# A change to a kernel

A Trainium2 kernel in raw Bass. Each change is traced through the code before it is run; then its result is given, and at the end why.

## The inputs

From the reference program:

~~~python
D_MODEL = 1024
BATCH = 1
SEQ = 512
DEPTH = 1
CHUNK = 64
D_MIX = D_MODEL
D_POOL = D_MIX // 2
D_LRU = D_MIX - D_POOL
POOL_WINDOWS = (2, 4, 8, 16)
POOL_GROUPS = len(POOL_WINDOWS)
POOL_GW = D_POOL // POOL_GROUPS
LRU_HEADS = 8
LRU_HD = D_LRU // LRU_HEADS
CONV_W = 4
LRU_C = 8.0
PEER_HEADS = 8
PEER_NKEYS = 128
PEER_N = PEER_NKEYS * PEER_NKEYS
PEER_DKEY = 256
PEER_TOPK = 16
PEER_BLOCK = 128
LN_EPS = 1e-5
ALPHA = (2.0 * DEPTH) ** 0.25
BETA = (8.0 * DEPTH) ** -0.25
kernel_name = "hybrid_pool_rglru_peer_deepnorm_adaln"
_drawn_inputs = setup_inputs
def setup_inputs(seed: int = 0) -> dict:
    key = jax.random.key(seed)
    ks = jax.random.split(key, 32)
    f32 = jnp.float32
    D = D_MODEL
    L = DEPTH
    def nrm(k, shape, s):
        return jax.random.normal(k, shape, f32) * s
    gate_slots = jnp.repeat(jnp.array([0.0, 0.0, 1.0, 0.0, 0.0, 1.0], f32), D)
    a_c = jax.random.uniform(ks[15], (L, D_LRU), f32, 0.9, 0.999)
    a0 = a_c ** (1.0 / LRU_C)
    return {
        "x": nrm(ks[0], (BATCH, SEQ, D), 1.0),
        "c": nrm(ks[1], (BATCH, D), 1.0),
        "ln0_g": 1.0 + nrm(ks[2], (D,), 0.02),
        "ln0_b": nrm(ks[3], (D,), 0.02),
        "ada_w": nrm(ks[4], (L, D, 6 * D), 0.2 * D ** -0.5),
        "ada_b": gate_slots + nrm(ks[5], (L, 6 * D), 0.02),
        "w_in": nrm(ks[6], (L, D, D_POOL + 2 * D_LRU), D ** -0.5),
        "pool_w": nrm(ks[7], (L, POOL_GROUPS, POOL_GW, POOL_GW), POOL_GW ** -0.5),
        "pool_scale": 1.0 + nrm(ks[8], (L, D_POOL), 0.02),
        "conv_w": nrm(ks[9], (L, CONV_W, 1, D_LRU), CONV_W ** -0.5),
        "conv_b": nrm(ks[10], (L, D_LRU), 0.02),
        "lru_wa": nrm(ks[11], (L, LRU_HEADS, LRU_HD, LRU_HD), LRU_HD ** -0.5),
        "lru_ba": nrm(ks[12], (L, LRU_HEADS, LRU_HD), 0.02),
        "lru_wx": nrm(ks[13], (L, LRU_HEADS, LRU_HD, LRU_HD), LRU_HD ** -0.5),
        "lru_bx": nrm(ks[14], (L, LRU_HEADS, LRU_HD), 0.02),
        "lru_lambda": jnp.log(a0) - jnp.log1p(-a0),
        "w_out": nrm(ks[16], (L, D_MIX, D), BETA * D_MIX ** -0.5),
        "ln1_g": 1.0 + nrm(ks[17], (L, D), 0.02),
        "ln1_b": nrm(ks[18], (L, D), 0.02),
        "peer_wq": nrm(ks[19], (L, D, PEER_HEADS * PEER_DKEY), D ** -0.5),
        "peer_k1": nrm(ks[20], (L, PEER_NKEYS, PEER_DKEY // 2), (PEER_DKEY // 2) ** -0.5),
        "peer_k2": nrm(ks[21], (L, PEER_NKEYS, PEER_DKEY // 2), (PEER_DKEY // 2) ** -0.5),
        "peer_u": nrm(ks[22], (L, PEER_N, D), D ** -0.5),
        "peer_v": nrm(ks[23], (L, PEER_N, D), BETA),
        "ln2_g": 1.0 + nrm(ks[24], (L, D), 0.02),
        "ln2_b": nrm(ks[25], (L, D), 0.02),
    }
def setup_inputs(seed=0):
    import zlib
    import numpy as np
    out = dict(_drawn_inputs(seed))
    spreads = {}
    factors = {'lru_ba': 19.445, 'lru_bx': 5.725, 'ln2_g': 8.167, 'ln2_b': 8.021, 'pool_scale': 2.791}
    for name, (base, spread) in spreads.items():
        noise = np.random.default_rng([zlib.crc32(name.encode()), seed]).standard_normal(out[name].shape)
        drawn = base * np.exp(spread * noise) if base else spread * noise
        out[name] = __import__('jax').numpy.asarray(drawn.astype(out[name].dtype))
    for name, factor in factors.items():
        out[name] = (out[name] * factor).astype(out[name].dtype)
    return out
~~~

## The kernel

This version passes the check below. Parts that the changes do not touch are left out, as marked.

~~~python
from contextlib import ExitStack
import concourse.bass as bass
from concourse import mybir
from concourse.alu_op_type import AluOpType as ALU
F32 = mybir.dt.float32
F32R = mybir.dt.float32r
F16 = mybir.dt.float16
U32 = mybir.dt.uint32
I32 = mybir.dt.int32
ACT = mybir.ActivationFunctionType
AX = mybir.AxisListType
P = 128
D = 1024
KD = D // P
S = 512
TB = S // P
DENSE = TB - 1
SD = DENSE * P
# ... lines 19 to 23 left out
H = 8
DK = 256
NK = 128
K = 16
PICKS = H * K
CHUNK_C = 512
# ... lines 30 to 33 left out
    (("wq", 0), 0), (("wq", 1), 3), (("wq", 2), 1), (("wq", 3), 2))
BY_VECTOR = (6, 6, 6, 5)
NSPLIT = len(BY_VECTOR)
MOD_UPPER = 64
# ... lines 38 to 44 stand in the diff
LN_EPS = 1e-5
ALPHA = 2.0 ** 0.25
LRU_C = 8.0
DROPPED = -3.0e38
PAD_P = max(WINDOWS)
PAD_C = 4
NT = NK
GT = 2
RT = 2 * GT
OUTS = 2 * DENSE
NGROUP = NT // GT
PER = 4
# ... lines 57 to 65 stand in the diff
STEPS = DENSE * 2 * 4
BATCH = PAIRS * TOK
# ... lines 68 to 74 stand in the diff
_n = 0
for _name, _w in (("c", 8), ("ada_b", 48), ("ln0_g", 8), ("ln0_b", 8), ("ln1_g", 8), ("ln1_b", 8),
                  ("pool_scale", 4), ("conv_b", 4), ("lru_ba", 4), ("lru_bx", 4), ("lam", 4),
                  ("conv_w", 16)):
# ... lines 79 to 81 left out
ROWS = ("ln0_g", "ln0_b", "ln1_g", "ln1_b", "ln2_g", "ln2_b", "gate1_b", "gate2_b")
FIN_PARTS = ((slice(0, D),),) * (DENSE - 1) + ((slice(0, D // 2), slice(D // 2, D)),) + ((slice(0, D),),)
BANKS_X = (2, 3, 4, 5, 6)
BANKS_R = (4, 5, 6, 2, 4, 5, 6, 4)
# ... lines 86 to 97 stand in the diff
AT_EXP = T_TURN - 2
AT_TURN = KD - 2
C_ID, C_IOTA, C_ONE, C_MEAN, C_EPS, C_CNT = 0, P, 2 * P, 3 * P, 3 * P + 1, 3 * P + 2
NCONST = C_CNT + NG * PAD_P
class Chain:
    def __init__(self, eng, sem, reg=None, per=0):
        self.eng, self.sem, self.reg, self.per, self.n = eng, sem, reg, per, 0
    def link(self, ins):
        ins.then_inc(self.sem, 1)
        self.n += 1
        self.eng.wait_ge(self.sem, self.n if self.reg is None else self.reg * self.per + self.n)
def build(nc, x, cols, rows, consts, ada_w, w_in, w_out, wq, pool_w, wa, wx, k1t, k2t, ut, u, v, out):
    ctx = ExitStack()
    with ctx:
        def sb(name, shape, dt=F32):
            return ctx.enter_context(nc.sbuf_tensor(name, shape, dt))
        def sem(name):
            return ctx.enter_context(nc.semaphore(name))
        gates = nc.dram_tensor("gates_dram", [NT // 2, P, NST, 2 * STAGE_T], F32, kind="Internal").ap()
        x_dram = nc.dram_tensor("x_between_dram", [TB, P, D], F32, kind="Internal").ap()
        early = nc.dram_tensor("early_dram", [T_EARLY, P, SD], F32, kind="Internal").ap()
        bank = [ctx.enter_context(nc.psum_tensor(f"bank{i}", [P, 512], F32)) for i in range(8)]
        row_g = sb("row_g", [P, D])
        row_b = sb("row_b", [P, D])
        row_gate = sb("row_gate", [P, D])
# ... lines 123 to 134 left out
        before = ExitStack()
        ARENA = 23552
        wbuf = before.enter_context(nc.sbuf_tensor("wbuf", [P, SLOTS * KD * CHUNK_C], F32))
        arena = before.enter_context(nc.sbuf_tensor("arena", [P, ARENA], F32))
# ... lines 139 to 143 left out
        v_raw = sb("v_raw", [P, RT, D])
        first_rows = sb("first_rows", [P, 2, D])
        gate_in = sb("gate_in", [P, 2, NST, 2, STAGE_T])
# ... lines 147 to 158 left out
        w_raw = sb("w_raw", [P, 2 * GT, SD])
# ... lines 160 to 163 left out
        ones = cst[:, C_ONE:C_ONE + P]
# ... lines 165 to 176 left out
        def carve(spec):
            at, got = 0, []
# ... lines 179 to 201 left out
        part = arena[:, ARENA - 2 * CHUNK_C:].rearrange("p (b n) -> p b n", b=2)
# ... lines 203 to 227 left out
        def last_v(j):
            return tuple(t[:, 4 * j:4 * j + 4, :].rearrange("p (m k) n -> p m (k n)", m=2) for t in (h_hi, h_lo))
        def last_w(j):
            return tuple(t.rearrange("p g k e -> p (g k e)")[:, 2 * j * SD:2 * (j + 1) * SD]
                         .rearrange("p (m n) -> p m n", m=2) for t in (u_hi, u_lo))
        s_x = [sem(f"x_landed{n}") for n in range(TB)]
        s_piece = [sem(f"piece_landed{n}") for n in range(SLOTS)]
        s_u = [sem(f"u_landed{n}") for n in range(RT)]
        s_v = [sem(f"v_pair_landed{n}") for n in range(2)]
        s_g = [sem(f"gate_pair_landed{n}") for n in range(2)]
        s_early = [sem(f"early_landed{n}") for n in range(2)]
        s_spill = [sem(f"early_stored{n}") for n in range(GT)]
        s_cst, s_col, s_rows, s_gatew, s_keys, s_out = (
# ... lines 241 to 246 stand in the diff
         s_poolev, s_conv, s_gmm, s_sig, s_absl, s_expl, s_decay, s_a, s_th, s_bsq, s_sqrt,
         s_lru, s_part, s_gatein, s_rowg, s_ymm, s_yres, s_x0mul, s_x0) = (
            sem(n) for n in (
# ... lines 250 to 255 left out
        (s_hmean, s_centre, s_qmm, s_qev, s_smm, s_sev, s_routed, s_e1e2, s_qsd,
         s_shift, s_exp, s_wt, s_hot, s_scmm, s_scev) = (
            sem(n) for n in (
# ... lines 259 to 262 left out
        s_hhi, s_hlo, s_uhi, s_ulo, s_vhi, s_vlo, s_whi, s_wlo, s_keyof = (
            sem(n) for n in ("h_hi_ready", "h_lo_ready", "u_hi_ready", "u_lo_ready", "v_hi_ready", "v_lo_ready",
                             "weighted_hi_ready", "weighted_lo_ready", "key_table_ready"))
        s_amm, s_act, s_w, s_vmm, s_acc, s_zacc, s_fsd, s_frs = (
            sem(n) for n in ("expert_summed", "expert_gelu", "expert_weighted", "value_summed", "value_added",
                             "picked_zeroed", "final_sd_ready", "final_times_gain"))
        s_fin = [sem(f"output{n}_ready") for n in range(TB)]
        s_wthi, s_wtlo = sem("weights_hi_ready"), sem("weights_lo_ready")
        s_onehot = sem("index_onehots_ready")
        s_first = sem("first_weights_landed")
        s_ada3 = sem("half_of_last_scale_landed")
        s_vg = sem("last_values_gated")
        s_xs, s_xb, s_xl = sem("residual_stored"), sem("residual_back"), sem("last_residual_back")
        s_rows_of = [sem(f"picked_rows_landed{n}") for n in range(NBUF)]
        s_pick, s_used, s_hnmm, s_hnat, s_dotg, s_pickg = (
            sem(n) for n in ("picks_ready", "picked_rows_used", "natural_h_summed", "natural_h_ready", "dots_gelu",
                             "picks_weighted"))
        s_evict = sem("closing_bank_read")
        s_cv, s_cl, s_cs, s_cg, s_cf, s_ff = (sem(n) for n in ("vector_step", "route_step", "softmax_step",
# ... lines 282 to 305 left out
        def weights(n):
# ... lines 307 to 309 left out
            at = (h % 2) * DK + half * P
# ... lines 311 to 316 left out
        def _(sp):
# ... lines 318 to 334 left out
            def load_u(i, c):
                tile = i * RT + (c + RT)
                sp.wait_ge(s_ulo, i * RT + (c + 1))
                sp.dma_start(u_raw[:, c % RT:c % RT + 1], ut[bass.ds(tile, 1)]
                             .rearrange("a p k n -> p a k n")).then_inc(s_u[c % RT], 16)
            def store_early(i, c):
                tile = i * RT + c
                sp.wait_ge(s_act, i * RT + (c + 1))
                sp.dma_start(early[bass.ds(tile, 1)].rearrange("a p n -> p a n"),
                             gelu_out[:, c % GT:c % GT + 1, :]).then_inc(s_spill[c % GT], 16)
# ... lines 345 to 347 left out
            with sp.Fori(0, X_STORE) as i:
                for s in range(RT):
                    load_u(i, s)
                    store_early(i, s)
            sp.wait_ge(s_x0, 2 * TB)
            sp.dma_start(x_dram.rearrange("t p d -> p t d"), xt[:, :, :]).then_inc(s_xs, 16)
            with sp.Fori(X_STORE, T_RANK // RT) as i:
                for s in range(RT):
                    load_u(i, s)
# ... lines 357 to 373 stand in the diff
            def load_gates(i, c):
                sp.dma_start(gate_in[:, c % 2:c % 2 + 1].rearrange("p a b j t -> p a (b j t)"),
                             gates[bass.ds(i * PER + c, 1)].rearrange("a p b n -> p a (b n)")
                             ).then_inc(s_g[c % 2], 16)
# ... lines 378 to 403 stand in the diff
                if late:
                    load_u(i, T_EARLY + c)
                sp.wait_ge(s_vlo, i * PER + (c + 1))
                load_v(i, c + 2)
                sp.wait_ge(s_w, i * PER + (c + 1))
                load_gates(i, c + 2)
                sp.wait_ge(s_wlo, i * PER + (c + 1))
                load_early(i, c + 2)
            for c in range(PER):
                load_pair(0, c)
            with sp.Fori(1, LOOPS) as i:
                for c in range(PER):
                    load_pair(i, c)
            for c in range(CLOSE):
                load_pair(LOOPS, c, False)
            sp.wait_ge(s_used, 2 * PICKS)
            sp.dma_start(x_last, x_dram[XB]).then_inc(s_xl, 16)
            sp.wait_ge(s_ulo, NT)
            sp.dma_start(x_back[:, 0:DENSE, :], x_dram[0:DENSE].rearrange("t p d -> p t d")).then_inc(s_xb, 16)
# ... lines 423 to 428 left out
            sp.wait_ge(s_out, 16 * sum(len(parts) for parts in FIN_PARTS))
        @block.gpsimd
        def _(pool):
# ... lines 432 to 435 left out
            def load_gate_bias(name):
                r = ROWS.index(name)
                pool.dma_start(row_gate[:, :], rows[r:r + 1, :].to_broadcast([P, D])).then_inc(s_gatein, 16)
            for buf in (zp[:, :, 0:PAD_P], pa[:, :, 0:PAD_P], pb[:, :, 0:PAD_P], zx[:, :, 0:PAD_C], wab, wxb):
                pool.memset(buf, 0.0).then_inc(s_zero, 1)
            def affine(n):
# ... lines 442 to 447 left out
                else:
                    pool.wait_ge(s_x0mul, tb + 1)
                    pool.tensor_tensor(xt[:, tb, :], xt[:, tb, :], row_b[:, :], ALU.add).then_inc(s_x0, 1)
# ... lines 451 to 486 left out
            def split_u(i, c):
                pool.wait_ge(s_uhi, i * RT + (c + 1))
                pool.tensor_tensor(u_lo[:, c % GT], u_raw[:, c % RT], u_hi[:, c % GT].bitcast(F32), ALU.subtract
                                   ).then_inc(s_ulo, 1)
            split_u(0, 0)
            split_u(0, 1)
            pool.wait_ge(s_wtlo, NZ + 2 * H)
            for n in range(2 * TB):
                split_u(0, GT + n)
                affine(n)
            with pool.Fori(2 * TB // RT, T_RANK // RT - 1) as i:
                for s in range(RT):
                    split_u(i, GT + s)
            for n in range(T_RANK - RT, T_RANK - 2):
                split_u(0, GT + n)
            pool.wait_ge(s_x0, 2 * TB)
            load_rows("ln2_g", "ln2_b")
            def fetch(n):
                of, k = (u, v_rows)[n // PICKS], n % PICKS
                if n >= NBUF:
                    pool.wait_ge(s_used, n - NBUF + 1)
                pool.indirect_dma_start(row_buf(n), None, of, bass.IndirectOffsetOnAxis(ap=pick_at[:, k:k + 1], axis=0)
                                        ).then_inc(s_rows_of[n % NBUF], 16)
# ... lines 510 to 515 stand in the diff
            for n in range(2, 2 * PICKS):
                fetch(n)
        @block.scalar
        def _(act):
# ... lines 520 to 525 left out
            def root_of_variance(nth, tb):
                act.wait_ge(s_aggr, TB * nth + tb + 1)
# ... lines 528 to 647 left out
            def hi_u(i, c):
                act.wait_ge(s_u[c % RT], i * 16 + 16 * (c // RT + 1))
                if c >= GT or not isinstance(i, int):
                    act.wait_ge(s_amm, i * RT + (c - (GT - 1)))
# ... lines 652 to 662 stand in the diff
            queries(0, 0, 0, True)
            queries(0, 1, 1, True)
            scores(0)
            for h in range(2, H):
# ... lines 667 to 669 left out
            hi_u(0, 0)
            hi_u(0, 1)
            scores(H - 2)
            rank_tiles(0, GT)
            scores(H - 1)
            rank_tiles(GT, AT_VAR)
# ... lines 676 to 679 left out
            rank_tiles(AT_EXP, T_TURN - 1)
            for n, (dst, scale) in enumerate(((i1T, 1.0), (i2T, 1.0), (wT[:, 0:2 * P], GATE_UP),
                                              (wT[:, 2 * P:SD], GATE_UP))):
                act.wait_ge(s_scmm, n + 1)
                src_at = (slice(0, SD), slice(0, SD), slice(0, 2 * P), slice(2 * P, SD))[n]
# ... lines 685 to 687 left out
                act.activation(dst[:, 0:SD // BATCH] if n < 2 else dst, made, ACT.Copy, scale=scale).then_inc(s_scev, 1)
            early_gelu(0, T_TURN - 1, BANKS_RANK)
            for n in range(T_TURN, T_RANK):
                early_gelu(0, n, BANKS_SCATTER)
            for step in range(STEPS):
                b = step // 4 % 2
                if step % 4 == 0:
                    act.wait_ge(s_stage[b], 16 * (step // 8 + 1))
                for q in range(4):
                    act.wait_ge(s_scmm, 4 + step * 4 + q + 1)
                    at = step % 4 * 16 + 4 * q
# ... lines 699 to 711 stand in the diff
                if c >= 2 or not isinstance(i, int) or i > 0:
                    act.wait_ge(s_wlo, i * PER + (c - 1))
                act.activation(w_raw[:, c % 2 * 2 + 1, :], bank[BANKS_SCATTER[c % 2]][:, 0:SD], ACT.Gelu_apprx_tanh
                               ).then_inc(s_act, 1)
            def hi_w(i, c):
                act.wait_ge(s_w, i * PER + (c + 1))
                if c >= 2 or not isinstance(i, int) or i > 0:
                    act.wait_ge(s_vmm, i * PER + (c - 1))
                act.activation(w_hi[:, c % 2], w_raw[:, c % 2 * 2:c % 2 * 2 + 2, :], ACT.Copy).then_inc(s_whi, 1)
            def prepare(i, c):
                hi_v(i, c + 1)
                late_gelu(i, c + 1)
                hi_u(i, T_EARLY + c + 3)
                hi_w(i, c + 1)
            for n in range(T_STORE):
                early_gelu(0, T_RANK + T_SCATTER + n, BANKS_SCATTER)
                if n == AT_NATURAL + 1:
                    act.wait_ge(s_part, 11)
# ... lines 730 to 739 stand in the diff
            for c in range(PER):
                prepare(0, c)
            with act.Fori(1, AT_GELU) as i:
                for c in range(PER):
                    prepare(i, c)
            act.wait_ge(s_used, PICKS)
            act.activation(pick_g[:, :], dots[:, :], ACT.Gelu_apprx_tanh).then_inc(s_dotg, 1)
            with act.Fori(AT_GELU, LOOPS) as i:
                for c in range(PER):
                    prepare(i, c)
            prepare(LOOPS, 0)
            late_gelu(LOOPS, 2)
            late_gelu(LOOPS, 3)
            act.wait_ge(s_ff, 1)
            act.activation(sd[:, XB:XB + 1], mv[:, XB, 1:2], ACT.Sqrt, bias=eps).then_inc(s_fsd, 1)
            act.wait_ge(s_amm, NT)
            for j in range(CLOSE):
                act.wait_ge(s_vg, j + 1)
                act.activation(last_v(j)[0], v_raw[:, 2 * j:2 * j + 2, :], ACT.Copy).then_inc(s_vhi, 1)
            for j in range(CLOSE):
                act.wait_ge(s_w, NGROUP - CLOSE + j + 1)
                act.activation(last_w(j)[0], w_raw[:, 2 * j:2 * j + 2, :], ACT.Copy).then_inc(s_whi, 1)
# ... lines 762 to 765 left out
        def _(pe):
            def modulation(j):
                pe.wait_ge(s_part, j + 1)
                if j in GATE_PIECES:
                    mm = pe.matmul(bank[GATE_BANKS[j]][:, :], ones, part[:, j % 2, :], start=True, stop=True)
                else:
                    at = 4 * j + (MOD_UPPER if j < NSPLIT else 0)
                    for m in range(4):
                        mm = pe.matmul(bank[7][:, at + m:at + m + 1], part[:, j % 2, m * P:(m + 1) * P],
                                       ones[:, 0:1], start=True, stop=True)
                mm.then_inc(s_modmm, 1)
# ... lines 777 to 843 left out
            pe.wait_ge(s_rowg, 2)
# ... lines 845 to 918 left out
            def scores(par, h, first, var_at):
# ... lines 920 to 922 left out
                for tb in range(TB):
                    for half in range(2):
                        at = (tb % 2) * DK + half * NK
# ... lines 926 to 946 left out
            def expert_inputs(i, c, b, free, chunks=range(KD)):
                if 0 in chunks:
                    pe.wait_ge(s_ulo, i * RT + (c + 1))
                    if free is not None:
                        pe.wait_ge(s_act, free)
                for k in chunks:
                    mm = thrice(bank[b][:, 0:SD], k, KD, ((u_hi[:, c % GT, k, :], u_lo[:, c % GT, k, :]),
                                                          (h_hi[:, k, 0:SD], h_lo[:, k, 0:SD])))
                if KD - 1 in chunks:
                    mm.then_inc(s_amm, 1)
# ... lines 957 to 969 left out
            for n, (m, blocks) in enumerate(((e1, range(DENSE)), (e2, range(DENSE)), (wt, range(2)),
                                             (wt, range(2, DENSE)))):
                if n == 1:
                    pe.wait_ge(s_act, T_TURN - 1)
# ... lines 974 to 976 left out
            def scatter(step):
                for q in range(4):
                    n, b = step * 2 + q // 2, (step * 2 + q // 2) % BUFS
                    pe.wait_ge(s_hot, n + 1)
                    pe.wait_ge(s_scev, step * 4 + q + 1)
                    for t in range(4):
                        pair, at = divmod(4 * (q % 2) + t, TOK)
                        pe.matmul(bank[q][:, t * P:(t + 1) * P], onehot[b][:, 1, pair, :, at],
                                  gate[b][:, 0, pair, :, at], start=True, stop=False)
                        mm = pe.matmul(bank[q][:, t * P:(t + 1) * P], onehot[b][:, 1, pair, :, at],
                                       gate[b][:, 1, pair, :, at], start=False, stop=True)
                    mm.then_inc(s_scmm, 1)
            expert_inputs(0, T_TURN - 1, BANKS_RANK[(T_TURN - 1) % GT], None, range(AT_TURN, KD))
            for c in range(T_TURN, T_RANK):
# ... lines 991 to 999 stand in the diff
                    pe.wait_ge(s_scev, 4 + SD // 4)
                    for k in range(KD):
                        at = bank[2 + k // 4][:, k % 4 * P:(k % 4 + 1) * P]
                        pe.matmul(at, h_hi[:, k, SD:].bitcast(F32), ident, start=True, stop=False)
# ... lines 1004 to 1012 stand in the diff
                o = 2 * (t.start // P) + half
                return thrice(bank[o][:, :], 0 if first else 1, 2 if last else 3, ((wh[:, t], wl[:, t]), (vh[:, d], vl[:, d])))
            def pair_of(q, j):
                return tuple(of[:, q, j, 0:SD] for of in (w_hi, w_lo)), tuple(of[:, q, j, :] for of in (v_hi, v_lo))
            def pair(i, c):
                expert_inputs(i, T_EARLY + c + 1, BANKS_SCATTER[(c + 1) % 2], i * RT + (T_EARLY + c))
                pe.wait_ge(s_wlo, i * PER + (c + 1))
                pe.wait_ge(s_vlo, i * PER + (c + 1))
                for t in range(DENSE):
                    for half in range(2):
                        for j in range(2):
                            w_of, v_of = pair_of(c % 2, j)
                            mm = values(w_of, v_of, t, half, isinstance(i, int) and i + c + j == 0, False)
# ... lines 1026 to 1035 stand in the diff
                expert_inputs(0, T_EARLY + c, BANKS_SCATTER[c % 2], T_EARLY + c - 1)
            pe.wait_ge(s_wlo, NGROUP - CLOSE)
            pe.wait_ge(s_vlo, NGROUP - CLOSE)
            for o in range(OUTS):
# ... lines 1040 to 1054 left out
        def _(ve):
# ... lines 1056 to 1062 left out
            def normalise(nth, tb):
                ve.wait_ge(s_sd, TB * nth + tb + 1)
                link(ve.reciprocal(rstd[:, tb:tb + 1], sd[:, tb:tb + 1]))
                ve.wait_ge(s_aggr, TB * nth + tb + 1)
                ve.tensor_scalar(xt[:, tb, :], xt[:, tb, :], mv[:, tb, 0:1], rstd[:, tb:tb + 1],
                                 ALU.subtract, ALU.mult).then_inc(s_ln, 1)
            def partial_modulation(j, chunks=range(KD)):
                if 0 in chunks:
                    if j == NSPLIT - 1:
                        ve.wait_ge(s_ada3, 16)
                    elif j < GATE_PIECES[2]:
                        wait_piece(ve, "ada", j)
                    else:
                        ve.wait_ge(s_late[j - GATE_PIECES[2]], 16)
                    if j >= 2:
                        ve.wait_ge(s_modmm, j - 1)
                src_of = piece("ada", j) if j < GATE_PIECES[2] else late_ada[j - GATE_PIECES[2]]
                end = BY_VECTOR[j] if j < NSPLIT else KD
                for k in chunks:
                    if j == NSPLIT - 1 and k == KD // 2:
                        wait_piece(ve, "ada", j)
                    if k == 0:
                        link(ve.tensor_scalar(part[:, j % 2, :], src_of[:, k, :], silu_c[:, k:k + 1],
                                              None, ALU.mult))
                        continue
                    last = ve.scalar_tensor_tensor(out=part[:, j % 2, :], in0=src_of[:, k, :],
                                                   scalar=silu_c[:, k:k + 1], in1=part[:, j % 2, :],
                                                   op0=ALU.mult, op1=ALU.add)
                    if k < end - 1:
# ... lines 1092 to 1101 stand in the diff
            def read_mod(a, b, pieces):
                ve.wait_ge(s_modmm, pieces)
                o = COLS["ada_b"][0]
                link(ve.tensor_tensor(mod[:, a:b], bank[7][:, a:b], col[:, o + a:o + b], ALU.add))
            def scales(shift, scale, g, b, out_scale, out_bias):
                ve.scalar_tensor_tensor(out=out_scale, in0=mod[:, scale:scale + 8], scalar=1.0, in1=vec(g),
                                        op0=ALU.add, op1=ALU.mult)
                link(ve.scalar_tensor_tensor(out=out_bias, in0=mod[:, scale:scale + 8], scalar=1.0, in1=vec(b),
                                             op0=ALU.add, op1=ALU.mult))
                ve.tensor_tensor(out_bias, out_bias, mod[:, shift:shift + 8], ALU.add).then_inc(s_sc, 1)
            def low_input(stage_of, banks, scale, bias, chunks=range(KD)):
                base = KD * stage_of
                ve.wait_ge(s_sc, stage_of + 1)
                for k in chunks:
                    full = h_full[:, k % 4, :]
                    ve.wait_ge(s_hhi, base + k + 1)
                    if k % 2 == 0:
                        if base + k >= 4:
                            ve.wait_ge(s_hlo, base + k - 3)
                        ve.tensor_scalar(full, bank[banks[k % len(banks)]][:, :], scale[:, k:k + 1],
                                         bias[:, k:k + 1], ALU.mult, ALU.add).then_inc(s_hfull_v, 1)
# ... lines 1123 to 1170 left out
            def convolve(channels):
                for t in range(CONV_W - 1):
                    for c in channels:
# ... lines 1174 to 1177 left out
                        last = ve.scalar_tensor_tensor(out=xc[:, c, :], in0=shifted, scalar=vec("conv_w", 4 * t + c),
                                                       in1=xc[:, c, :], op0=ALU.mult, op1=ALU.add)
# ... lines 1180 to 1185 left out
            low_weights_of(4)
            partial_modulation(5)
            convolve((0, 1))
# ... lines 1189 to 1195 stand in the diff
                ve.wait_ge(s_sig, 2 * c + 2)
                last = ve.tensor_tensor(xc[:, c, :], gi[:, c, :], xc[:, c, :], ALU.mult)
            link(last)
# ... lines 1199 to 1203 left out
            for c in range(4):
                ve.wait_ge(s_th, c + 1)
                ve.scalar_tensor_tensor(out=gi[:, c, :], in0=gi[:, c, :], scalar=1.0, in1=gr[:, c, :],
                                        op0=ALU.add, op1=ALU.mult).then_inc(s_bsq, 1)
            ve.wait_ge(s_zev, 8)
            bufs = (zp, pa, pb, pa, pb)
            def window_sums(n):
                a, b, w = bufs[n], bufs[n + 1], WINDOWS[n]
                link(ve.tensor_tensor(b[:, n:, PAD_P:], a[:, n:, PAD_P:], a[:, n:, PAD_P - w // 2:PAD_P - w // 2 + S],
                                      ALU.add))
# ... lines 1214 to 1242 left out
            def affine(tb):
# ... lines 1244 to 1247 left out
                ve.tensor_tensor(xt[:, tb, :], xt[:, tb, :], row_b[:, :], ALU.add).then_inc(s_x0, 1)
# ... lines 1249 to 1259 left out
            def last_residual():
                tb = TB - 1
                ve.wait_ge(s_x0, tb + 1)
                for half in range(2):
# ... lines 1264 to 1266 left out
                    ve.tensor_tensor(y_gated[:, n % 4, :], bank[n % Y_BANKS][:, :],
                                     row_gate[:, half * 512:(half + 1) * 512], ALU.mult).then_inc(s_yres, 1)
# ... lines 1269 to 1281 left out
            def residual(tb):
                ve.wait_ge(s_x0, tb + 1)
                for half in range(2):
                    n = 2 * tb + half
                    ve.wait_ge(s_ymm, n + 1)
                    ve.tensor_tensor(y_gated[:, n % 4, :], bank[n % Y_BANKS][:, :],
                                     row_gate[:, half * 512:(half + 1) * 512], ALU.mult).then_inc(s_yres, 1)
# ... lines 1289 to 1296 left out
            ve.wait_ge(s_rowg, 2)
# ... lines 1298 to 1331 left out
            step = Chain(ve, s_cl).link
            def route(h):
# ... lines 1334 to 1363 left out
                ve.tensor_reduce(e2[:, :, h * K:(h + 1) * K], eb, AX.X, ALU.add).then_inc(s_e1e2, 1)
# ... lines 1365 to 1390 left out
            ve.wait_ge(s_scev, 4)
            for b in range(2):
                ve.sem_inc(s_stage[b], 16)
# ... lines 1394 to 1400 left out
            def split_u(i, c):
                ve.wait_ge(s_uhi, i * RT + (c + 1))
                ve.tensor_tensor(u_lo[:, c % GT], u_raw[:, c % RT], u_hi[:, c % GT].bitcast(F32), ALU.subtract
                                 ).then_inc(s_ulo, 1)
# ... lines 1405 to 1413 left out
            split = T_RANK
            for step in range(STEPS):
                index_onehots(2 * step)
                if step == 0:
                    gate_onehots(0)
                    index_onehots(1)
                else:
# ... lines 1421 to 1431 stand in the diff
                ve.wait_ge(s_act, T_EARLY + c + 1)
                made = w_raw[:, c % 2 * 2:c % 2 * 2 + 2, :].rearrange("p j (b t) -> p j b t", b=NST)
# ... lines 1434 to 1439 stand in the diff
                ve.wait_ge(s_whi, c + 1)
                ve.tensor_tensor(w_lo[:, c % 2, :, 0:SD], w_raw[:, c % 2 * 2:c % 2 * 2 + 2, :], w_hi[:, c % 2].bitcast(F32),
                                 ALU.subtract).then_inc(s_wlo, 1)
            done = [0]
            def picks(count):
                for n in range(done[0], done[0] + count):
                    k, rows_of = n % PICKS, row_buf(n)
                    ve.wait_ge(s_rows_of[n % NBUF], 16 * (n // NBUF + 1))
                    if n == 0:
                        ve.wait_ge(s_hnat, 2)
                    if n < PICKS:
                        ve.scalar_tensor_tensor(out=rows_of, in0=rows_of, scalar=1.0, in1=h_nat[:, :], op0=ALU.mult,
                                                op1=ALU.mult, accum_out=dots[:, k:k + 1]).then_inc(s_used, 1)
                        continue
                    if n == PICKS:
                        ve.wait_ge(s_pickg, 1)
                        ve.wait_ge(s_zacc, 1)
                    else:
                        ve.wait_ge(s_used, n)
# ... lines 1459 to 1479 stand in the diff
            for c in range(split, early_end):
                split_u(0, c)
                n = c - split
                if n == 0:
                    partial_modulation(10, range(KD // 2))
                if n == 1:
# ... lines 1486 to 1496 stand in the diff
            lo_w(0)
            for c in range(PER * LOOPS):
                prepare(c)
# ... lines 1500 to 1505 stand in the diff
            c = PER * LOOPS
            gate_values(0)
            lo_v(c + 1)
            weigh(c + 1)
            split_u(0, T_EARLY + c + 3)
# ... lines 1511 to 1515 left out
            def final_times_gain(x_of, tb, nth):
                ve.wait_ge(s_ff, nth + 1)
                ve.scalar_tensor_tensor(out=x_of, in0=x_of, scalar=mv[:, tb, 0:1], in1=row_g[:, :],
                                        op0=ALU.subtract, op1=ALU.mult).then_inc(s_frs, 1)
            def final_output(x_of, tb, nth):
                ve.wait_ge(s_fsd, nth + 1)
                link(ve.reciprocal(rstd[:, tb:tb + 1], sd[:, tb:tb + 1]))
                ve.wait_ge(s_frs, nth + 1)
# ... lines 1524 to 1527 left out
            ve.wait_ge(s_used, 2 * PICKS)
# ... lines 1529 to 1536 left out
            for j in range(CLOSE):
                hi, lo = last_v(j)
                ve.wait_ge(s_vhi, NGROUP - CLOSE + j + 1)
                ve.tensor_tensor(lo, v_raw[:, 2 * j:2 * j + 2, :], hi.bitcast(F32), ALU.subtract).then_inc(s_vlo, 1)
            for j in range(CLOSE):
                hi, lo = last_w(j)
                ve.wait_ge(s_whi, NGROUP - CLOSE + j + 1)
                ve.tensor_tensor(lo, w_raw[:, 2 * j:2 * j + 2, :], hi.bitcast(F32), ALU.subtract).then_inc(s_wlo, 1)
            def evict(o):
                ve.wait_ge(s_vmm, PER * LOOPS + o + 1)
# ... lines 1547 to 1560 left out
            for tb in range(DENSE):
                for half in range(2):
                    o = 2 * tb + half
                    piece_x = x_back[:, tb, halves[half]]
                    ve.wait_ge(s_vmm, PER * LOOPS + OUTS + o + 1)
# ... lines 1566 to 1615 left out
~~~

## The check

Each version is built for the chip and then run in the instruction-level simulator with its race detector on. The run must end, and the outputs must be finite and agree with the reference within bounds. A version can fail by a data race, a semaphore race, a deadlock, NaN or inf, wrong values, a read of memory that it has not written, or a refusal by the build. The simulator fills memory that was never written with NaN and refuses most reads of bytes that still belong to an earlier tile.

## Change 1, to the kernel above

~~~diff
--- before.py
+++ after.py
@@ -38,7 +38,7 @@
 SPARE_N = 3 * P
 SPARE_FIRST, SPARE_ADA, SPARE_Z, SPARE_Q = 12, 2, 6, 5
 GATE_PIECES = (4, 5, 10, 11)
-GATE_BANKS = {4: 6, 5: 5, 10: 0, 11: 1}
+GATE_BANKS = {4: 6, 5: 5}
 SLOTS = 4
 CAND_A = 4 * K
 CAND = CAND_A + (K - 4) * 4
@@ -57,9 +57,10 @@
 LOOPS = NGROUP // PER - 1
 CLOSE = 2
 NBUF = 6
-AT_GELU = 7
-SLOT_PAIRS = 4
-EXTRA_FROM = PER * AT_GELU - (PICKS - SLOT_PAIRS * PER * AT_GELU)
+AT_GELU = 8
+GATE_ROWS = 3
+PICKS_AT = ((0, 0, 1, 1) + tuple(4 + c % 2 for c in range(PER, PER * AT_GELU))
+            + tuple(4 + (c % 2 or c in (34, 46)) for c in range(PER * AT_GELU, PER * LOOPS)))
 DH = D // 2
 TOK = 2
 PAIRS = 4
@@ -68,7 +69,7 @@
 BUFS = 4
 STAGE_T = 64
 NST = SD // STAGE_T
-T_TURN, T_RANK, T_SCATTER, T_STORE = 35, 36, 20, 8
+T_TURN, T_RANK, T_SCATTER, T_STORE = 35, 36, STEPS, 4
 T_EARLY = T_RANK + T_SCATTER + T_STORE
 GATE_UP = 2.0 ** 15
 COLS = {}
@@ -86,12 +87,10 @@
 NZ = 12
 Z_BANKS = 4
 Y_BANKS = 7
-FIRST_V = 2
-AT_NATURAL = 3
-FIRST_HI = T_STORE - 2
-AT_GATE2 = T_STORE - 1
+AT_NATURAL = 1
 X_STORE = 4
 LAST_STORE = tuple(slice(a, a + NT // 8) for a in range(0, NT // 2, NT // 8))
+assert sum(PICKS_AT[:PER * AT_GELU]) == PICKS and sum(PICKS_AT) == 2 * PICKS
 BANKS_RANK = (7, 1)
 BANKS_SCATTER = (7, 6)
 AT_VAR = 12
@@ -241,6 +240,8 @@
             sem(n) for n in ("cst_landed", "col_landed", "rows_landed", "gatew_landed", "keys_landed",
                              "out_stored"))
         s_stage = [sem(f"stage_stored{n}") for n in range(2)]
+        s_last = [sem(f"last_gates_stored{n}") for n in range(len(LAST_STORE))]
+        s_grow = sem("late_gate_block_summed")
         s_late = [sem(f"late_ada_landed{n}") for n in range(2)]
         s_tap = sem("last_tap_ready")
         (s_zero, s_silu, s_modmm, s_sc, s_aggr, s_sd, s_ln, s_tr, s_hfull_v, s_hfull_a, s_zmm, s_zev, s_poolmm, s_pooly,
@@ -357,17 +358,12 @@
                     store_early(i, s)
             sp.wait_ge(s_xs, 16)
             sp.dma_start(late_ada[0], ada_w[10]).then_inc(s_late[0], 16)
-            def store_gates(i, b, pairs):
+            def store_gates(i, b, pairs, done):
                 sp.dma_start(gates[pairs, :, i * 2 + b:i * 2 + b + 1, :].rearrange("g p a n -> p g a n"),
                              stage[b].rearrange("p (g j a) t -> p g a (j t)", j=2, a=1)[:, pairs]
-                             ).then_inc(s_stage[b], 16)
-            for n in range(T_SCATTER):
-                load_u(0, T_RANK + n)
-                half = n * NST // T_SCATTER
-                if (n + 1) * NST // T_SCATTER > half:
-                    sp.wait_ge(s_scev, 4 + (half + 1) * STAGE_T // 4)
-                    store_gates(half // 2, half % 2, slice(0, NT // 2) if half < NST - 1 else LAST_STORE[0])
-                store_early(0, T_RANK + n)
+                             ).then_inc(done, 16)
+            def store_last(n):
+                store_gates(DENSE - 1, 1, LAST_STORE[n], s_last[n])
             def load_v(i, c):
                 sp.dma_start(v_raw[:, c % 2 * 2:c % 2 * 2 + 2, :], v[bass.ds(i * 8 + 2 * c, 2)].rearrange("a p n -> p a n")
                              ).then_inc(s_v[c % 2], 16)
@@ -378,26 +374,51 @@
             def load_early(i, c):
                 sp.dma_start(w_raw[:, c % 2 * 2:c % 2 * 2 + 1, :], early[bass.ds(i * PER + c, 1)]
                              .rearrange("a p n -> p a n")).then_inc(s_early[c % 2], 16)
+            def load_v(i, c):
+                sp.dma_start(v_raw[:, c % 2 * 2:c % 2 * 2 + 2, :], v[bass.ds(i * 8 + 2 * c, 2)].rearrange("a p n -> p a n")
+                             ).then_inc(s_v[c % 2], 16)
+            def load_gates(i, c):
+                sp.dma_start(gate_in[:, c % 2:c % 2 + 1].rearrange("p a b j t -> p a (b j t)"),
+                             gates[bass.ds(i * PER + c, 1)].rearrange("a p b n -> p a (b n)")
+                             ).then_inc(s_g[c % 2], 16)
+            def load_early(i, c):
+                sp.dma_start(w_raw[:, c % 2 * 2:c % 2 * 2 + 1, :], early[bass.ds(i * PER + c, 1)]
+                             .rearrange("a p n -> p a n")).then_inc(s_early[c % 2], 16)
+            for n in range(T_SCATTER):
+                load_u(0, T_RANK + n)
+                half = n * NST // T_SCATTER
+                if (n + 1) * NST // T_SCATTER > half:
+                    sp.wait_ge(s_scev, 4 + (half + 1) * STAGE_T // 4)
+                    if half < NST - 1:
+                        store_gates(half // 2, half % 2, slice(0, NT // 2), s_stage[half % 2])
+                    else:
+                        store_last(0)
+                store_early(0, T_RANK + n)
+                if n == T_SCATTER - 2:
+                    sp.wait_ge(s_stage[0], 16 * (DENSE + 1))
+                    load_v(0, 0)
+            load_u(0, T_RANK + T_SCATTER)
+            store_last(2)
+            store_early(0, T_RANK + T_SCATTER)
+            load_u(0, T_RANK + T_SCATTER + 1)
+            store_last(1)
+            store_early(0, T_RANK + T_SCATTER + 1)
+            load_u(0, T_RANK + T_SCATTER + 2)
+            sp.wait_ge(s_last[0], 16)
+            load_gates(0, 0)
+            sp.wait_ge(s_part, 11)
+            load_early(0, 0)
+            store_early(0, T_RANK + T_SCATTER + 2)
+            load_u(0, T_RANK + T_SCATTER + 3)
+            load_v(0, 1)
+            store_last(3)
+            load_gates(0, 1)
+            load_early(0, 1)
+            store_early(0, T_RANK + T_SCATTER + 3)
             sp.wait_ge(s_scmm, 4 + SD // 4)
             sp.dma_start(late_ada[1], ada_w[11]).then_inc(s_late[1], 16)
-            for s in range(T_STORE):
-                load_u(0, T_RANK + T_SCATTER + s)
-                store_early(0, T_RANK + T_SCATTER + s)
-                if 0 < s + 1 < len(LAST_STORE):
-                    store_gates(DENSE - 1, 1, LAST_STORE[s + 1])
-                if s == FIRST_V:
-                    sp.wait_ge(s_stage[0], 16 * (DENSE + 1))
-                    load_v(0, 0)
-                if s == FIRST_V + 1:
-                    load_v(0, 1)
-                if s == FIRST_V + 4:
-                    sp.wait_ge(s_stage[1], 16 * (DENSE + len(LAST_STORE)))
-                    sp.wait_ge(s_part, 11)
-                    load_early(0, 0)
-                    load_gates(0, 0)
-                if s == FIRST_V + 5:
-                    load_gates(0, 1)
-                    load_early(0, 1)
+            for n in range(1, len(LAST_STORE)):
+                sp.wait_ge(s_last[n], 16)
             for s in range(GT):
                 sp.wait_ge(s_spill[s], 16 * T_EARLY // GT)
             def load_pair(i, c, late=True):
@@ -510,6 +531,7 @@
             v_rows = v.rearrange("t p d -> (t p) d")
             pool.wait_ge(s_pick, 1)
             pool.wait_ge(s_stage[0], 16 * (DENSE + 1))
+            pool.wait_ge(s_w, 1)
             for n in range(2):
                 fetch(n)
             pool.wait_ge(s_part, 12)
@@ -652,11 +674,11 @@
                 act.activation(u_hi[:, c % GT], u_raw[:, c % RT], ACT.Copy).then_inc(s_uhi, 1)
             def early_gelu(i, c, banks):
                 act.wait_ge(s_amm, i * RT + (c + 1))
+                hi_u(i, c + GT)
                 if c >= GT or not isinstance(i, int):
                     act.wait_ge(s_spill[c % GT], i * 32 + 16 * (c // GT))
                 act.activation(gelu_out[:, c % GT, :], bank[banks[c % GT]][:, 0:SD], ACT.Gelu_apprx_tanh
                                ).then_inc(s_act, 1)
-                hi_u(i, c + GT)
             def rank_tiles(a, b):
                 for n in range(a, b):
                     early_gelu(0, n, BANKS_RANK)
@@ -699,13 +721,13 @@
                     dst = stage[b][:, :, at:at + 4].rearrange("p i t -> p t i")
                     act.activation(dst, bank[q][:, :].rearrange("p (t i) -> p t i", t=4), ACT.Copy,
                                    scale=1.0 / GATE_UP).then_inc(s_scev, 1)
-                done = (step + 1) * T_SCATTER // STEPS
-                if done > step * T_SCATTER // STEPS:
-                    early_gelu(0, T_RANK + done - 1, BANKS_SCATTER)
+                early_gelu(0, T_RANK + step, BANKS_SCATTER)
             def hi_v(i, c):
                 act.wait_ge(s_v[c % 2], i * 32 + 16 * (c // 2 + 1))
                 if c >= 2 or not isinstance(i, int) or i > 0:
                     act.wait_ge(s_vmm, i * PER + (c - 1))
+                else:
+                    act.wait_ge(s_last[c], 16)
                 act.activation(v_hi[:, c % 2], v_raw[:, c % 2 * 2:c % 2 * 2 + 2, :], ACT.Copy).then_inc(s_vhi, 1)
             def late_gelu(i, c):
                 act.wait_ge(s_amm, i * PER + (T_EARLY + c + 1))
@@ -730,10 +752,7 @@
                     for half in range(2):
                         act.wait_ge(s_hnmm, half + 1)
                         act.activation(h_nat[:, half * DH:(half + 1) * DH], bank[2 + half][:, :], ACT.Copy).then_inc(s_hnat, 1)
-                if n == FIRST_HI:
-                    act.wait_ge(s_stage[1], 16 * (DENSE + len(LAST_STORE)))
-                    hi_v(0, 0)
-            act.wait_ge(s_stage[0], 16 * (DENSE + 1))
+            hi_v(0, 0)
             late_gelu(0, 0)
             hi_u(0, T_EARLY + 2)
             hi_w(0, 0)
@@ -991,9 +1010,8 @@
                 expert_inputs(0, c, BANKS_SCATTER[c % GT], c - (GT - 1))
             for step in range(STEPS):
                 scatter(step)
-                for at in range(step * KD * T_SCATTER // STEPS, (step + 1) * KD * T_SCATTER // STEPS):
-                    c, k = T_RANK + at // KD, at % KD
-                    expert_inputs(0, c, BANKS_SCATTER[c % GT], c - (GT - 1), range(k, k + 1))
+                c = T_RANK + step
+                expert_inputs(0, c, BANKS_SCATTER[c % GT], c - (GT - 1))
             for c in range(T_RANK + T_SCATTER, T_EARLY):
                 expert_inputs(0, c, BANKS_SCATTER[c % GT], c - (GT - 1))
                 if c == T_RANK + T_SCATTER + AT_NATURAL:
@@ -1004,9 +1022,13 @@
                         mm = pe.matmul(at, h_lo[:, k, SD:].bitcast(F32), ident, start=False, stop=True)
                         if k % 4 == 3:
                             mm.then_inc(s_hnmm, 1)
-                if c == T_RANK + T_SCATTER + AT_GATE2:
-                    modulation(10)
-                    modulation(11)
+            def late_gate_block(g):
+                pe.wait_ge(s_part, 11 + g // 4)
+                pe.wait_ge(s_act, T_EARLY + PER + g + 2)
+                if g >= 2:
+                    pe.wait_ge(s_rowg, 2 + g - 1)
+                pe.matmul(bank[BANKS_SCATTER[(g + 1) % 2]][:, SD:], ones, part[:, g // 4, g % 4 * P:(g % 4 + 1) * P],
+                          start=True, stop=True).then_inc(s_grow, 1)
             def values(w_of, v_of, t, half, first, last):
                 (wh, wl), (vh, vl) = w_of, v_of
                 t, d = slice(t * P, (t + 1) * P), slice(half * DH, (half + 1) * DH)
@@ -1026,10 +1048,13 @@
                 mm.then_inc(s_vmm, 1)
             expert_inputs(0, T_EARLY, BANKS_SCATTER[0], T_EARLY - 1)
             pe.wait_ge(s_hnat, 2)
-            pe.wait_ge(s_rowg, 4)
             for c in range(PER):
                 pair(0, c)
-            with pe.Fori(1, LOOPS) as i:
+            for i in range(1, GATE_ROWS):
+                for c in range(PER):
+                    pair(i, c)
+                    late_gate_block((i - 1) * PER + c)
+            with pe.Fori(GATE_ROWS, LOOPS) as i:
                 for c in range(PER):
                     pair(i, c)
             for c in range(PER * LOOPS + 1, NGROUP):
@@ -1092,10 +1117,10 @@
                         link(last)
                 if end - 1 in chunks:
                     last.then_inc(s_part, 1)
-            def add_gate_row(nth):
-                ve.wait_ge(s_gatein, 16 * (nth + 1))
+            def add_gate_row():
+                ve.wait_ge(s_gatein, 16)
                 for b in range(2):
-                    j = GATE_PIECES[2 * nth + b]
+                    j = GATE_PIECES[b]
                     ve.wait_ge(s_modmm, j + 1)
                     part_row = row_gate[:, b * 512:(b + 1) * 512]
                     ve.tensor_tensor(part_row, part_row, bank[GATE_BANKS[j]][:, :], ALU.add).then_inc(s_rowg, 1)
@@ -1189,7 +1214,7 @@
             low_weights_of(5)
             convolve((2, 3))
             low_weights_of(6)
-            add_gate_row(0)
+            add_gate_row()
             partial_modulation(6)
             low_weights_of(7)
             for c in range(4):
@@ -1421,11 +1446,10 @@
                     index_onehots(2 * step + 1)
                     gate_onehots(2 * step)
                 gate_onehots(2 * step + 1)
-                if (split - T_RANK) * STEPS * 2 <= (2 * step + 3) * T_SCATTER:
-                    if split == T_RANK:
-                        ve.wait_ge(s_ulo, split)
-                    split_u(0, split)
-                    split += 1
+                if step == 0:
+                    ve.wait_ge(s_ulo, split)
+                split_u(0, split)
+                split += 1
             def weigh(c):
                 ve.wait_ge(s_early[c % 2], 16 * (c // 2 + 1))
                 ve.wait_ge(s_g[c % 2], 16 * (c // 2 + 1))
@@ -1434,6 +1458,8 @@
                 ve.tensor_tensor(made, made, gate_in[:, c % 2].rearrange("p b j t -> p j b t"), ALU.mult).then_inc(s_w, 1)
             def lo_v(c):
                 ve.wait_ge(s_vhi, c + 1)
+                if c < 2:
+                    ve.wait_ge(s_last[2 + c], 16)
                 ve.tensor_tensor(v_lo[:, c % 2], v_raw[:, c % 2 * 2:c % 2 * 2 + 2, :], v_hi[:, c % 2].bitcast(F32),
                                  ALU.subtract).then_inc(s_vlo, 1)
             def lo_w(c):
@@ -1459,21 +1485,31 @@
                     ve.scalar_tensor_tensor(out=picked[:, :], in0=rows_of, scalar=pick_g[:, k:k + 1], in1=picked[:, :],
                                             op0=ALU.mult, op1=ALU.add).then_inc(s_used, 1)
                 done[0] += count
+            def add_late_gate_block(g):
+                part_row = row_gate[:, g * P:(g + 1) * P]
+                ve.wait_ge(s_gatein, 32)
+                ve.wait_ge(s_grow, g + 1)
+                ve.tensor_tensor(part_row, part_row, bank[BANKS_SCATTER[(g + 1) % 2]][:, SD:], ALU.add).then_inc(s_rowg, 1)
             def prepare(c):
+                n = PICKS_AT[c]
                 if c == AT_GELU * PER:
                     lo_v(c + 1)
                     ve.wait_ge(s_dotg, 1)
                     ve.tensor_tensor(pick_g[:, :], pick_g[:, :], pick_w[:, :], ALU.mult).then_inc(s_pickg, 1)
                     picks(2)
                 else:
-                    picks(1)
+                    picks(1 if n else 0)
                     lo_v(c + 1)
-                    picks(1)
+                    picks(1 if n > 1 else 0)
                 weigh(c + 1)
-                picks(1)
+                picks(1 if n > 2 else 0)
                 split_u(0, T_EARLY + c + 3)
-                picks(2 if EXTRA_FROM <= c < AT_GELU * PER else 1)
+                picks(max(n - 3, 0))
                 lo_w(c + 1)
+                if c in (1, 2):
+                    partial_modulation(11, range((c - 1) * KD // 2, c * KD // 2))
+                if PER < c <= PER + 2 * 4:
+                    add_late_gate_block(c - PER - 1)
             ve.wait_ge(s_scmm, 4 + SD // 4)
             link = Chain(ve, s_cg).link
             early_end = T_EARLY + 2
@@ -1486,11 +1522,6 @@
                     partial_modulation(10, range(KD // 2, KD))
                     ve.wait_ge(s_part, 11)
                     ve.memset(picked[:, :], 0.0).then_inc(s_zacc, 1)
-                if n == 4:
-                    partial_modulation(11, range(KD // 2))
-                if n == 5:
-                    partial_modulation(11, range(KD // 2, KD))
-            add_gate_row(1)
             lo_v(0)
             weigh(0)
             split_u(0, T_EARLY + 2)
@@ -1500,6 +1531,7 @@
             halves = (slice(0, DH), slice(DH, D))
             def gate_values(j):
                 ve.wait_ge(s_v[j], 16 * (NGROUP // 2))
+                ve.wait_ge(s_rowg, 10)
                 pair_v = v_raw[:, 2 * j:2 * j + 2, :]
                 ve.tensor_tensor(pair_v, pair_v, row_gate[:, :].unsqueeze(1).to_broadcast([P, 2, D]), ALU.mult
                                  ).then_inc(s_vg, 1)
~~~

### Trace

1. Hunks in order.
- `GATE_BANKS` loses pieces 10 and 11 (banks 0, 1).
- `AT_GELU` 8, `GATE_ROWS` 3, `PICKS_AT` table.
- `T_SCATTER` 24, `T_STORE` 4; `AT_NATURAL` 1.
- New semaphores `s_last[0..3]`, `s_grow`.
- SP: `store_gates` takes its semaphore; stores and first loads are reordered.
- Pool: `wait_ge(s_w, 1)` before fetches.
- ACT: `hi_u` moves ahead of the spill wait; `hi_v` gets `s_last`; the `s_stage` waits go.
- PE: one tile per scatter step; `late_gate_block` writes columns 384:512 of banks 7/6; the `s_rowg` 4 wait goes.
- DVE: `add_gate_row` once; `s_last` in `lo_v`; `add_late_gate_block`; `partial_modulation(11)` inside `prepare`; `gate_values` waits `s_rowg` 10.

2. Constants. `STEPS` = 3·2·4 = 24 and `T_EARLY` = 36+24+4 = 64, as before. `PICKS_AT`: 2, then 28 entries of 4 or 5 giving 126, so 128 by c=31. Then 112+14+2 = 128 more. At c=32 the calls are 2+1+1 = 4, matching the entry. The assert holds.

3. Do the gate stores keep their counts? Stores fall at n=3, 7, ..., 23, waiting `s_scev` 20, 36, ..., 100, which is sixteen evictions per half. `s_stage[0]` reaches 16+48 = 64. `s_stage[1]` reaches 48, and ACT at step 20 needs 16·(20//8+1) = 48. Met.

4. Does `load_gates(0, 0)` read stored gates? Its pair 0 lies in `LAST_STORE[0]`, covered by `s_last[0]`. Blocks 1 and 3 went out on `s_stage[1]`. ACT waited for 48 at step 20, and SP waited for `s_scev` 100, which follows it. Even blocks are covered by the `s_stage[0]` 64 wait at n=22. Pair 1 is in the same slice. Pair 2 onwards follows the waits on `s_last[1..3]`.

5. Removed `s_stage` waits on ACT. `hi_v(0, 0)` waits `s_v[0]`, whose load SP issued after `s_stage[0]` 64. Each last slice is 32·64 = 2048 floats, the size of one slot of `v_hi` or `v_lo`. The waits 0, 1 in `hi_v` and 2, 3 in `lo_v` fit a layout of `v_hi` followed by `v_lo`. The declaration of `stage` is left out, as are those of `late_ada` and `row_buf`.

6. Could the hand-over hang? `early_gelu(0, 60)` needs `s_spill[0]` 480, met by tile 58's store. `early_gelu(0, 62)` needs 496, from the store of tile 60, which SP issues before `load_u(0, 61)`. `load_u(0, 62)` waits for split 62, which needs `hi_u(62)`, inside `early_gelu(60)`. `s_part` 11 comes at DVE n=1, which needs no `hi_u` later than `hi_u(61)`. `store_early(0, 63)` needs gelu 63, whose `hi_u(65)` uses the tile loaded by `load_u(0, 61)`. No cycle.

7. `hi_u` ahead of the spill wait: it needs `s_amm` c+1, the value the preceding line already awaited. That also proves PE is done with that `u_hi` slot. Nothing is lost.

8. Picks. `fetch(0)` needs `s_w` 1, from `weigh(0)`, before the first pick at `prepare(2)`. `s_part` 12 comes at the end of `prepare(2)`; pick 2 is first wanted at `prepare(4)`. `prepare(1)` waits `s_modmm` 10, reached by pieces 0..9. At c=31 DVE has made `s_used` 128, so ACT's wait before `Fori(8, ...)` is met. ACT's gelu precedes `hi_v(8, 1)`, which `lo_v(33)` awaits.

9. Banks 0 and 1. Piece 10 and 11 sums no longer land there, so the removed `s_rowg` 4 wait guarded nothing that remains. Banks 2 and 3 are still guarded by `s_hnat` 2.

10. The new blocks, forward direction. Let p be the running pair. After pair p, block g = p−4 goes to `BANKS_SCATTER[(g + 1) % 2]`, the bank just filled by `expert_inputs` with late tile p+1. The wait `s_act` ≥ 64+4+g+2 = 64+p+2 means the gelu of that tile is done. For g=0: p=4, late tile 5, count 70, exact. So the ACT read and the block write do not meet. The matmul is 128 columns, `ones` stationary, legal.

11. Does it deadlock? ACT's gelu of late tile p+1 needs `s_vmm` p through `hi_v` and `s_wlo` p, both earlier. DVE at `prepare(g+5)` waits `s_grow` g+1, given after pair g+4. It proceeds.

12. What orders the DVE read against the next writer of that bank? Block g is read by `bank[BANKS_SCATTER[(g + 1) % 2]][:, SD:]` at the end of `prepare(g+5)`. The next PE write in the same bank is not block g+2, but `expert_inputs` of pair g+6 (late tile g+7, same parity). Take g=0: block 0 in bank 6, read at the end of `prepare(5)`; pair 6 writes late tile 7 into bank 6.

13. Test pair 6's conditions. `s_ulo` for tile 71 comes from `split_u` in `prepare(4)`. `free` is `s_act` 70, the gelu of late tile 5. PE has first passed pair 5 (`s_wlo` 6, from `prepare(4)`) and block 1, which has no `s_rowg` wait since g<2 and needs gelu of late tile 6. That gelu needs `s_wlo` 5. None of these comes from `prepare(5)`'s final add.

14. Does the `s_rowg` wait close it? For g=2 it asks for `2 + g - 1` = 3, meaning block 0 read. But it stands in `late_gate_block(2)`, after pair 6 and its `expert_inputs`. Middle case g=3: bank 7, read in `prepare(8)`; pair 9 writes bank 7. Before it, block 4 asks for `s_rowg` 5, blocks 0..2 only. Again open. For g=7, `prepare(12)` against pair 12's next same-bank write at pair 13: no gate block intervenes at all.

15. Are the bytes disjoint? Yes, 0:384 against 384:512. The Trainium skill's PSUM page says a TensorE write and a VectorE read in one bank × quadrant collide even at disjoint columns, and must be guarded by bank. Here all four quadrants coincide. ACT's gelu of late tile g+7 is equally unordered with that read. The `start=True` of `expert_inputs` also clears the bank's written bits, though not its data.

16. Remaining places: `gate_values` waits `s_rowg` 10 = 2+8, exact. Row columns g·128 match `part[:, g // 4]`, with piece 10 in slot 0 and 11 in slot 1. What later shares `part`'s arena bytes is left out.

17. Weighing: counts, picks and hand-over hold. The fault met first is the unordered bank sharing from block 0 on: pair 6's matmuls into bank 6 against the DVE add of `prepare(5)`. The order is missing on every schedule; actual overlap in time depends on pace, and a purely byte-wise detector would let it by. The forecast is a PSUM bank conflict.

Verdict before the run: it fails with a data race (chance of passing: 42 in 100).

### Result

The version failed with a data race.

~~~text
PsumBankConflict: PSUM bank conflict (core 0): PE WRITE(bank6) and the earlier DVE READ(bank6) both use PSUM bank 6, partitions 0-31, and nothing orders them: the earlier instruction is DVE instruction #1081 and engine PE is only synchronized with DVE instructions through #1071.
Prior Instruction I-9234 : DVE TensorTensor wait:S[late_gate_block_summed]>=1 out=[dt.float32@row_gate_set:[[1024, 128], [1, 128]]] in=[dt.float32@row_gate_set:[[1024, 128], [1, 128]], dt.float32@bank6_set+384:[[512, 128], [1, 128]]] op=AluOpType.add  update:S[gate_rows_ready]++1
Current Instruction I-6616 :  PE Matmult wait:S[expert_gelu]>=70 out=[dt.float32@bank6_set:[[512, 128], [1, 384]]] in=[dt.float32r@h_hi_set:[[4096, 128], [1, 384]], dt.float32r@u_hi_set+1024:[[2048, 128], [1, 128]]] start_tensor_calc=True stop_tensor_calc=False tile_size=(128, 128) tile_position=(0, 0) 
~~~

## Trying a fix

Steps 12 to 14 found this. DVE #1081 is block 0's add from `bank6_set+384` in `prepare(5)`; the PE matmul with `expert_gelu` at least 70 is pair 6's `expert_inputs`. PE knows DVE only through #1071. Pair p needs `s_rowg` p-3 first, pairs 12 and 13 included.

~~~diff
--- before.py
+++ after.py
@@ -1053,8 +1053,11 @@
             for i in range(1, GATE_ROWS):
                 for c in range(PER):
+                    pe.wait_ge(s_rowg, i * PER + c - 3)
                     pair(i, c)
                     late_gate_block((i - 1) * PER + c)
             with pe.Fori(GATE_ROWS, LOOPS) as i:
                 for c in range(PER):
+                    if c < 2:
+                        pe.wait_ge(s_rowg, GATE_ROWS * PER + c - 3)
                     pair(i, c)
             for c in range(PER * LOOPS + 1, NGROUP):
~~~

Before pair p the wait covers block p-6, whose add ends `prepare(p-1)`. That call needs tile p of pair p-1, not pair p, so no cycle arises. Pairs 12 and 13 ask for 9 and 10, and later rows find them met. A single wait for 10 before pair 12 would hang, since `prepare(12)` needs tile 13. ACT's next gelu follows the matmuls. The left-out arena layout, in which `part` lies, remains the main risk. Chance of passing: 77 in 100.

The patched version passed the check.

The passing run bears out the cause; the patched version was not run on a chip. The patch cures the fault: its waits of 3 to 10 before pairs 6 to 13 cover blocks 0 to 7, and those before pairs 4 and 5 are already met. It gives up the overlap of `expert_inputs` in pairs 6 to 13 with the end of DVE's preceding `prepare`. The `s_rowg` wait in `late_gate_block` is now redundant.

## Why change 1 failed

The deciding rule is stated by the message and by the Trainium skill's PSUM page: accesses by two engines to one bank and quadrant must be ordered, even at disjoint columns. By that page, an overlap on a chip raises `PSUM_COLLISION` and the reader mostly gets wrong data. Before the change, `GATE_BANKS` sent the late gate sums to banks 0 and 1, and `pe.wait_ge(s_rowg, 4)` held PE until DVE had read them, before any value pair.

The trace in hindsight. The forecast was right, and steps 12 to 14 decided it. The result settles step 17's doubt about "a purely byte-wise detector": the checker goes by bank, since columns 0:384 and 384:512 conflicted. The conflicts traced for g=3 and g=7, and the gelu of late tile g+7 in step 15, were not reported; the waits before `pair` in the patched version order these too. Step 5's layout of `v_hi` and `v_lo` was a guess about left-out declarations, and step 16 left `part`'s later sharing open; the patched version passed with both as they stood.

To carry over. When spare columns of a PSUM bank already in rotation are given to a second use, find the next access to that bank, read or write, by each engine other than the spare columns' reader, in the quadrants they share. Check that each such access is ordered after the spare columns' read, by a wait of its own or through another engine, and not merely that the next spare-column matmul is.
